# A change to a kernel

A Trainium2 kernel in raw Bass. Each change is traced through the code before it is run; then its result is given, and at the end why.

## The inputs

From the reference program:

~~~python
D_MODEL = 1024
BATCH = 1
SEQ = 256
DEPTH = 1
GRID_W = 64
CTX_LEN = 256
N_MIXERS = 2
MIXER_NA = 0
MIXER_CONV = 1
N_HEADS = 16
HEAD_DIM = D_MODEL // N_HEADS
WIN_ROWS = 8
WIN_COLS = 16
CONV_WIDTH = 31
N_EXPERTS = 32
TOP_K = 4
D_EXPERT = D_MODEL
SWIGLU_LIMIT = 7.0
SWIGLU_ALPHA = 1.702
EXPERT_BLOCK = 256
NORM_EPS = 1e-6
kernel_name = "hybrid_natten_conformer_moe_diffusion_block"
_drawn_inputs = setup_inputs
def setup_inputs(seed: int = 0) -> dict:
    key = jax.random.key(seed)
    ks = jax.random.split(key, 24)
    d, e, f = D_MODEL, N_EXPERTS, D_EXPERT
    n_na = len(range(MIXER_NA, DEPTH, N_MIXERS))
    n_conv = len(range(MIXER_CONV, DEPTH, N_MIXERS))
    nrm = lambda k, shp, s: jax.random.normal(k, shp, jnp.float32) * s
    return {
        'x': nrm(ks[0], (BATCH, SEQ, d), 1.0),
        'c': nrm(ks[1], (BATCH, d), 1.0),
        'ctx': nrm(ks[2], (BATCH, CTX_LEN, d), 1.0),
        'c_ctx': nrm(ks[3], (d,), 1.0),
        'w_ada': nrm(ks[4], (DEPTH, d, 6 * d), 0.5 * d ** -0.5),
        'b_ada': nrm(ks[5], (DEPTH, 6 * d), 0.01),
        'norm_g': 1.0 + nrm(ks[6], (DEPTH, 4, d), 0.1),
        'w_qkv': nrm(ks[7], (n_na, d, 3 * d), d ** -0.5),
        'w_o': nrm(ks[8], (n_na, d, d), d ** -0.5),
        'rpb': nrm(ks[9], (n_na, N_HEADS, 2 * WIN_ROWS - 1, 2 * WIN_COLS - 1), 0.1),
        'w_pw1': nrm(ks[10], (n_conv, d, 2 * d), d ** -0.5),
        'b_pw1': nrm(ks[11], (n_conv, 2 * d), 0.01),
        'w_dw': nrm(ks[12], (n_conv, CONV_WIDTH, d), CONV_WIDTH ** -0.5),
        'b_dw': nrm(ks[13], (n_conv, d), 0.01),
        'cn_g': 1.0 + nrm(ks[14], (n_conv, d), 0.1),
        'cn_b': nrm(ks[15], (n_conv, d), 0.01),
        'w_pw2': nrm(ks[16], (n_conv, d, d), d ** -0.5),
        'b_pw2': nrm(ks[17], (n_conv, d), 0.01),
        'w_router': nrm(ks[18], (DEPTH, d, e), d ** -0.5),
        'b_router': nrm(ks[19], (DEPTH, e), 0.01),
        'w_gu': nrm(ks[20], (DEPTH, e, d, 2 * f), d ** -0.5),
        'b_gu': nrm(ks[21], (DEPTH, e, 2 * f), 0.01),
        'w_down': nrm(ks[22], (DEPTH, e, f, d), f ** -0.5),
        'b_down': nrm(ks[23], (DEPTH, e, d), 0.01),
    }
def setup_inputs(seed=0):
    import zlib
    import numpy as np
    out = dict(_drawn_inputs(seed))
    spreads = {}
    factors = {'rpb': 3.64, 'b_router': 2.826, 'b_gu': 8.0, 'b_down': 8.0}
    for name, (base, spread) in spreads.items():
        noise = np.random.default_rng([zlib.crc32(name.encode()), seed]).standard_normal(out[name].shape)
        drawn = base * np.exp(spread * noise) if base else spread * noise
        out[name] = __import__('jax').numpy.asarray(drawn.astype(out[name].dtype))
    for name, factor in factors.items():
        out[name] = (out[name] * factor).astype(out[name].dtype)
    return out
~~~

## The kernel

This version passes the check below. Parts that the changes do not touch are left out, as marked.

~~~python
from contextlib import ExitStack
import concourse.bass as bass
from concourse import mybir
F32 = mybir.dt.float32
BF16 = mybir.dt.bfloat16
I32 = mybir.dt.int32
U32 = mybir.dt.uint32
ALU = mybir.AluOpType
ACT = mybir.ActivationFunctionType
AX = mybir.AxisListType
P = 128
D = 1024
KC = D // P
SEQ = 256
CTX = 256
TT = SEQ // P
TA = (SEQ + CTX) // P
KEYS = SEQ + CTX
HEADS = 16
HD = D // HEADS
GRID_W = 64
WIN_ROWS, WIN_COLS = 8, 16
RPB_R, RPB_C = 2 * WIN_ROWS - 1, 2 * WIN_COLS - 1
ROWS = SEQ // GRID_W
BROWS = ROWS + 2
E = 32
TOPK = 4
EPS = 1e-6
LIMIT = 7.0
ALPHA = 1.702
MASKED = -1e30
SLOTS = 64
BANK = 512
GU = 2 * D
UC = D // P
RING = 4
def build(nc, x, c_cols, ctx, w_ada, b_ada_cols, b_ada, norm_cols, norm_g, w_qkv, w_o, rpb,
          w_router, b_router, w_gu, b_gu, w_down, b_down, out):
    with ExitStack() as stack:
        def sb(name, shape, dt=F32):
            return stack.enter_context(nc.sbuf_tensor(name, shape, dt))
        def sem(name):
            return stack.enter_context(nc.semaphore(name))
        psum = stack.enter_context(nc.psum_tensor("psum", [P, 8, BANK], F32))
        warena = sb("warena", [P, 3 * KC * D])
        gu_slot = [warena[:, k * GU:(k + 1) * GU] for k in range(KC)]
        dn0 = KC * GU
        down_slot = [warena[:, dn0 + f * D:dn0 + (f + 1) * D] for f in range(KC)]
        ada_slot = gu_slot
        q_words = KC * BANK
        qkv_at = [dn0, dn0 + q_words] + [b * q_words for b in range(4)]
        qkv_blk = [warena[:, a:a + q_words].rearrange("p (k n) -> p k n", k=KC) for a in qkv_at]
        bias0 = 3 * KC * D - HEADS * BROWS * GRID_W
        bias = warena[:, bias0:].rearrange("p (h r w) -> p h r w", h=HEADS, r=BROWS)
        bada_rows = warena[:, bias0 - D:bias0]
        wo_sb = warena[:, 0:KC * D].rearrange("p (k n) -> p k n", k=KC)
        parena = sb("parena", [P, 14 * D])
        hT = parena[:, 0:4 * D].rearrange("p (k n) -> p k n", k=KC)
        xn = parena[:, 4 * D:8 * D].rearrange("p (t n) -> p t n", t=TA)
        kT = parena[:, 4 * D:8 * D].rearrange("p (k n) -> p k n", k=KC)
        v_sb = parena[:, 8 * D:12 * D].rearrange("p (t n) -> p t n", t=TA)
        qT = parena[:, 12 * D:14 * D].rearrange("p (k n) -> p k n", k=KC)
        oT = parena[:, 2 * D:4 * D].rearrange("p (k n) -> p k n", k=KC)
        acc = parena[:, 4 * D:6 * D].rearrange("p (t n) -> p t n", t=TT)
        h2T = parena[:, 6 * D:8 * D].rearrange("p (k n) -> p k n", k=KC)
        square = parena[:, 8 * D:9 * D]
        scaled = parena[:, 9 * D:11 * D].rearrange("p (t n) -> p t n", t=TT)
        bd_sb = parena[0:E, 11 * D:12 * D]
        eq, geq = (parena[:, 12 * D + i * 256:12 * D + (i + 1) * 256]
                   .rearrange("p (t k e) -> p t k e", t=TT, k=TOPK) for i in range(2))
        x_sb = sb("x_sb", [P, TT, D])
        h2 = sb("h2", [P, TT, D])
        ctx_sb = h2
        ring2 = h2[:].rearrange("p t n -> p (t n)")
        g2_row = sb("g2_row", [P, D])
        work = sb("work", [P, 6 * D])
        g1_row, sh2_row, a2_row = (work[:, i * D:(i + 1) * D] for i in range(3))
        ada_acc = work[:, 3 * D:4 * D]
        ada_rows = work[:, 3 * D:3 * D + BANK]
        ring = [ring2[:, 0:D], ring2[:, D:2 * D], work[:, 4 * D:5 * D], work[:, 5 * D:6 * D]]
        probs = [work[:, (3 + i) * D:(4 + i) * D].rearrange("p (t n) -> p t n", t=TT) for i in range(2)]
        probsT = [a.rearrange("p (k n) -> p k n", k=TA) for a in (work[:, 5 * D:6 * D], parena[:, 0:D])]
        xg_sb, gate_sb, up_sb, sig_sb, hid_sb, y_sb = (work[:, i * BANK:(i + 1) * BANK] for i in range(6))
        xgT, hidT = (work[:, i * BANK:(i + 1) * BANK].rearrange("p (c h s) -> p c h s", c=KC // 2, h=2)
                     for i in (6, 7))
        sel = work[:, 8 * BANK:8 * BANK + TT * SLOTS].rearrange("p (t s) -> p t s", t=TT)
        sel_gate = work[:, 9 * BANK:9 * BANK + TT * 2 * SLOTS].rearrange("p (t c s) -> p t c s", t=TT, c=2)
        selT = work[:, 10 * BANK:10 * BANK + SEQ]
        bgu_raw = ring2[0:3 * E, :]
        bgu3 = sb("bgu3", [3 * E, GU], BF16)
        expert_no = sb("expert_no", [3 * E, 1])
        pick = sb("pick", [3 * E, SLOTS], BF16)
# ... lines 93 to 96 left out
        before = sb("before", [P, P])
        ones = sb("ones", [P, P])
        slot_no = sb("slot_no", [P, SEQ])
        c_sb = sb("c_sb", [P, KC, 2])
        csig = sb("csig", [P, KC, 2])
# ... lines 102 to 104 left out
        ada = sb("ada", [P, 2 * KC, 2])
        a1 = sb("a1", [P, KC, 2])
        ss = sb("ss", [P, 12])
        var = sb("var", [P, 12])
        std = sb("std", [P, 12])
        rstd = sb("rstd", [P, 12])
        negmax = sb("negmax", [P, HEADS, TT])
        psumexp = sb("psumexp", [P, HEADS, TT])
        rsum = sb("rsum", [P, HEADS, TT])
        logits = parena[:, 13 * D + SEQ:13 * D + SEQ + TT * E].rearrange("p (t e) -> p t e", t=TT)
        top8 = sb("top8", [P, TT, 8])
        idx8 = sb("idx8", [P, TT, 8], U32)
        idxf = sb("idxf", [P, TT, 8])
        ntop = sb("ntop", [P, TT])
        e4 = sb("e4", [P, TT, TOPK])
        e4s = sb("e4s", [P, TT])
        e4r = sb("e4r", [P, TT])
        g4 = sb("g4", [P, TT, TOPK])
        member = parena[:, 13 * D + 2 * SEQ:13 * D + 2 * SEQ + TT * E].rearrange("p (t e) -> p t e", t=TT)
        gates = sb("gates", [P, TT, E])
        gatesT = parena[0:E, 13 * D:13 * D + SEQ]
        pos = sb("pos", [P, TT, E])
        nblk = sb("nblk", [1, E])
        one_row = sb("one_row", [1, E])
        cum = sb("cum", [1, E + 1])
        first_block = sb("first_block", [1, E + 1], I32)
        x_in, ctx_in, consts_in, tables_in, rows_in, bias_in, wo_in, out_done = (
            sem(n) for n in ("x_in", "ctx_in", "consts_in", "tables_in", "rows_in", "bias_in", "wo_in", "out_done"))
        ada_in = [sem(f"ada_in{k}") for k in range(KC)]
        qkv_in = [sem(f"qkv_in{b}") for b in range(6)]
        ring_in = [sem(f"ring_in{r}") for r in range(RING)]
        bada_in, bdown_in = sem("bada_in"), sem("bdown_in")
        const_ready, bias_masked = sem("const_ready"), sem("bias_masked")
        csig_ready, silu_ready = sem("csig_ready"), sem("silu_ready")
        squares, vars_ready, std_ready, rstd_ready, xn_ready = (
            sem(n) for n in ("squares", "vars_ready", "std_ready", "rstd_ready", "xn_ready"))
        ada_used, ada_ready, a1_ready = sem("ada_used"), sem("ada_ready"), sem("a1_ready")
        xT_ps, hT_dve, hT_act = sem("xT_ps"), sem("hT_dve"), sem("hT_act")
        proj_ps, proj_sb = sem("proj_ps"), sem("proj_sb")
        ada_step, ada_sum_ps, rows_ready = sem("ada_step"), sem("ada_sum_ps"), sem("rows_ready")
        scores_ps, negmax_ready, probs_ready = sem("scores_ps"), sem("negmax_ready"), sem("probs_ready")
        probsT_ps, probsT_sb, pv_ps, rsum_ready = (
            sem(n) for n in ("probsT_ps", "probsT_sb", "pv_ps", "rsum_ready"))
        oT_ready, attn_out_ps, norm_ready = sem("oT_ready"), sem("attn_out_ps"), sem("norm_ready")
        bgu_in, bgu_step, adaT_ps, ada_rows_ps, ada_rows_sb = (
            sem(n) for n in ("bgu_in", "bgu_step", "adaT_ps", "ada_rows_ps", "ada_rows_sb"))
        res_step, x1_ready, h2_ready = sem("res_step"), sem("x1_ready"), sem("h2_ready")
        h2T_ps, h2T_dve, h2T_act, logits_ps = sem("h2T_ps"), sem("h2T_dve"), sem("h2T_act"), sem("logits_ps")
        route_step = sem("route_step")
        route, top_exp, member_ready, gates_ready, pos_ps = (
            sem(n) for n in ("route", "top_exp", "member_ready", "gates_ready", "pos_ps"))
        gatesT_ps, gatesT_sb, bdown_ps, blocks_ready = (
            sem(n) for n in ("gatesT_ps", "gatesT_sb", "bdown_ps", "blocks_ready"))
        gu_in = [sem(f"gu_in{k}") for k in range(KC)]
        down_in = [sem(f"down_in{k}") for k in range(KC // 2)]
        slots_used, sel_ready, selT_ps, selT_sb = (
            sem(n) for n in ("slots_used", "sel_ready", "selT_ps", "selT_sb"))
        xg_ps, xg_sb_ready, gu_ps, swiglu, sig_ready = (
            sem(n) for n in ("xg_ps", "xg_sb_ready", "gu_ps", "swiglu", "sig_ready"))
        xgT_ps, xgT_sb, hidT_ps, hidT_sb = (sem(n) for n in ("xgT_ps", "xgT_sb", "hidT_ps", "hidT_sb"))
        y_ps, y_ready, comb_ps, comb_taken = (
            sem(n) for n in ("y_ps", "y_ready", "comb_ps", "comb_taken"))
        fin_step, fin_ready = sem("fin_step"), sem("fin_ready")
        block = stack.enter_context(nc.Block())
        N_CONST = 12
        USES = KC + KC // 2
        COUNTED = USES - 2
        XG, TURN, GATE, UP, YB, COMB, SELB = 0, 1, 2, 3, 4, 5, 7
        def expert_slot_dma(sp, s, e):
            if s < KC:
                src = w_gu[bass.ds(e, 1), s * P:(s + 1) * P, :].rearrange("o p n -> (o p) n")
                sp.dma_start(gu_slot[s], src).then_inc(gu_in[s], 16)
            else:
                f = s - KC
                src = w_down[bass.ds(e, 1), 2 * f * P:2 * (f + 1) * P, :].rearrange("o (c p) n -> (o p) c n", c=2)
                dst = warena[:, dn0 + 2 * f * D:dn0 + 2 * (f + 1) * D].rearrange("p (c n) -> p c n", c=2)
                sp.dma_start(dst, src).then_inc(down_in[f], 16)
        @block.sync
        def _(sp):
            sp.dma_start(c_sb[:], c_cols).then_inc(consts_in, 16)
            sp.dma_start(bac[:], b_ada_cols).then_inc(consts_in, 16)
            sp.dma_start(ng0[:], norm_cols).then_inc(consts_in, 16)
            sp.dma_start(x_sb[:], x[0].rearrange("(t p) n -> p t n", p=P)).then_inc(x_in, 16)
            sp.dma_start(ctx_sb[:], ctx[0].rearrange("(t p) n -> p t n", p=P)).then_inc(ctx_in, 16)
            for k in range(KC):
                sp.dma_start(ada_slot[k], w_ada[0, k * P:(k + 1) * P, 0:2 * D]).then_inc(ada_in[k], 16)
            wq = w_qkv[0].rearrange("(k p) n -> p k n", p=P)
            for b in range(6):
                if b >= 2:
                    sp.wait_ge(ada_used, 2 * (b - 1))
                sp.dma_start(qkv_blk[b], wq[:, :, b * BANK:(b + 1) * BANK]).then_inc(qkv_in[b], 16)
            sp.wait_ge(proj_ps, 8)
            for i in range(4):
                sp.dma_start(bada_rows[32 * i:32 * i + 1, :], b_ada[0:1, (2 + i) * D:(3 + i) * D]).then_inc(bada_in, 16)
            for a in range(2):
                for r in range(BROWS):
                    row = WIN_ROWS - 1 - 2 - a + r
                    src = bass.AP(tensor=rpb.tensor, offset=row * RPB_C + WIN_COLS - 1 - (GRID_W - 1),
                                  ap=[[1, GRID_W], [RPB_R * RPB_C, HEADS], [1, GRID_W]])
                    sp.dma_start(bias[GRID_W * a:GRID_W * (a + 1), :, r, :], src).then_inc(bias_in, 16)
            sp.dma_start(wr_sb[:], w_router[0].rearrange("(k p) e -> p k e", p=P)).then_inc(tables_in, 16)
            sp.dma_start(br_sb[:], b_router.to_broadcast([P, E])).then_inc(tables_in, 16)
            sp.wait_ge(proj_ps, 16)
            sp.dma_start(wo_sb, w_o[0].rearrange("(k p) n -> p k n", p=P)).then_inc(wo_in, 16)
            sp.wait_ge(proj_ps, 24)
            for s in range(4, KC):
                expert_slot_dma(sp, s, 0)
            sp.wait_ge(rows_ready, 4)
            for part in range(3):
                sp.dma_start(bgu_raw[part * E:(part + 1) * E, :], b_gu).then_inc(bgu_in, 16)
            sp.wait_ge(scores_ps, HEADS)
            for s in range(KC, USES):
                expert_slot_dma(sp, s, 0)
            sp.wait_ge(attn_out_ps, TT)
            sp.dma_start(bd_sb, b_down[0]).then_inc(bdown_in, 16)
            for s in range(4):
                expert_slot_dma(sp, s, 0)
            sp.wait_ge(blocks_ready, 1)
            with sp.Fori(1, E) as e:
                done = sp.value_load(first_block[0:1, bass.ds(e, 1)], min_val=1, max_val=4 * E)
                for s in range(USES):
                    if s == KC - 1:
                        sp.wait_ge(gu_ps, 2 * done)
                    elif s == USES - 1:
                        sp.wait_ge(y_ps, done)
                    else:
                        sp.wait_ge(slots_used, COUNTED * done + (s + 1 if s < KC else s))
                    expert_slot_dma(sp, s, e)
            for t in range(TT):
                sp.wait_ge(fin_ready, t + 1)
                sp.dma_start(out[0, t * P:(t + 1) * P, :], h2[:, t, :]).then_inc(out_done, 16)
            sp.wait_ge(out_done, 16 * TT)
        @block.gpsimd
        def _(pool):
            made = 0
            def make(ins):
                nonlocal made
                made += 1
                ins.then_inc(const_ready, 1)
                pool.wait_ge(const_ready, made)
# ... lines 245 to 263 left out
            for i in range(4 * KC):
# ... lines 265 to 267 left out
                if i >= RING:
                    last = i - RING
                    pool.wait_ge(ada_step, (KC + 1) * (last // KC) + last % KC + 1)
                pool.dma_start(ring[i % RING], w_ada[0, k * P:(k + 1) * P, (2 + cb) * D:(3 + cb) * D]) \
                    .then_inc(ring_in[i % RING], 16)
# ... lines 273 to 288 left out
            split = 0
            def part_of(ins):
                nonlocal split
                split += 1
                ins.then_inc(bgu_step, 1)
                pool.wait_ge(bgu_step, split)
# ... lines 295 to 302 left out
        def _(pe):
# ... lines 304 to 316 left out
            for k in range(KC):
                if k >= 4:
                    pe.wait_ge(hT_dve if k % 2 == 0 else hT_act, k // 2 - 1)
                for t in range(TA):
                    mm = pe.transpose(psum[:, k % 4, t * P:(t + 1) * P], xn[:, t, k * P:(k + 1) * P], ident[:])
                mm.then_inc(xT_ps, 1)
            def ada_sum(cb):
                pe.wait_ge(ada_step, (KC + 1) * (cb + 1))
                if cb >= 1:
                    pe.wait_ge(rows_ready, cb)
                for h in range(2):
                    mm = pe.matmul(psum[:, 6 + h, :], ones[:], ada_acc[:, h * BANK:(h + 1) * BANK],
                                   start=True, stop=True)
                mm.then_inc(ada_sum_ps, 1)
            pe.wait_ge(hT_dve, KC // 2)
            pe.wait_ge(hT_act, KC // 2)
            for n in range(24):
# ... lines 334 to 351 left out
                if n in (13, 16, 19, 22):
                    ada_sum((13, 16, 19, 22).index(n))
            def scores(h):
                j, r = h // 2, HD * (h % 2)
                if h < 2:
# ... lines 357 to 367 left out
                mm.then_inc(scores_ps, 1)
            def turn_probs(h):
                pe.wait_ge(norm_ready, h + 1)
                if h >= 1:
                    pe.wait_ge(probsT_sb, h)
                for k in range(TA):
                    for t in range(TT):
                        o = (k % 2) * SEQ + t * P
                        mm = pe.transpose(psum[:, 4 + k // 2, o:o + P], probs[h % 2][:, t, k * P:(k + 1) * P], ident[:])
                mm.then_inc(probsT_ps, 1)
            def values(j):
                pe.wait_ge(probsT_sb, 2 * j + 2)
                if j < 2:
                    pe.wait_ge(rows_ready, 4)
                else:
                    pe.wait_ge(oT_ready, j - 1)
                for k in range(TA):
                    for o in range(2):
                        h = 2 * j + o
                        mm = pe.matmul(psum[o * HD:(o + 1) * HD, 6 + j % 2, 0:SEQ], v_sb[:, k, h * HD:(h + 1) * HD],
                                       probsT[o][:, k, :], start=(k == 0), stop=(k == TA - 1))
                mm.then_inc(pv_ps, 1)
# ... lines 390 to 405 left out
            for k in range(KC):
                if k >= 4:
                    pe.wait_ge(h2T_dve if k % 2 == 0 else h2T_act, k // 2 - 1)
                for t in range(TT):
                    mm = pe.transpose(psum[:, k % 4, t * P:(t + 1) * P], h2[:, t, k * P:(k + 1) * P], ident[:])
# ... lines 411 to 414 left out
            for t in range(TT):
                for k in range(KC):
                    mm = pe.matmul(psum[:, 4, t * E:(t + 1) * E], h2T[:, k, t * P:(t + 1) * P], wr_sb[:, k, :],
                                   start=(k == 0), stop=(k == KC - 1))
            mm.then_inc(logits_ps, 1)
            pe.wait_ge(member_ready, TT)
            pe.matmul(psum[:, 5, 0:E], before[:], member[:, 0, :], start=True, stop=True)
            pe.matmul(psum[:, 5, E:2 * E], ones[:], member[:, 0, :], start=True, stop=False)
            pe.matmul(psum[:, 5, E:2 * E], before[:], member[:, 1, :], start=False, stop=True)
            pe.matmul(psum[:, 5, 2 * E:3 * E], ones[:], member[:, 0, :], start=True, stop=False)
            pe.matmul(psum[:, 5, 2 * E:3 * E], ones[:], member[:, 1, :], start=False, stop=True).then_inc(pos_ps, 1)
            pe.wait_ge(gates_ready, TT)
            for t in range(TT):
# ... lines 428 to 431 left out
            for t in range(TT):
                for h in range(2):
                    mm = pe.matmul(psum[:, 2 * t + h, :], gatesT[:, t * P:(t + 1) * P],
                                   bd_sb[:, h * BANK:(h + 1) * BANK], start=True, stop=True)
            mm.then_inc(bdown_ps, 1)
            def combine(g, n):
                t, h = n // 2, n % 2
                if n == 0:
                    pe.wait_ge(y_ready, g + 1)
                    pe.wait_ge(selT_sb, g + 1)
                pe.wait_ge(comb_taken, 4 * g + n + 3)
                half = slice(h * SLOTS, (h + 1) * SLOTS)
                pe.matmul(psum[:, COMB + h, :], selT[half, t * P:(t + 1) * P], y_sb[half, :],
                          start=True, stop=True).then_inc(comb_ps, 1)
            pe.wait_ge(blocks_ready, 1)
            pe.wait_ge(bgu_step, 6)
            pe.wait_ge(comb_taken, 4)
            with pe.Fori(0, E) as e:
                g_first = pe.value_load(first_block[0:1, bass.ds(e, 1)], min_val=0, max_val=4 * E)
                g_end = pe.value_load(first_block[0:1, bass.ds(e + 1, 1)], min_val=1, max_val=4 * E)
                with pe.Fori(g_first, g_end) as g:
                    pe.wait_ge(sel_ready, g + 1)
                    pe.wait_ge(selT_sb, g + 1)
                    for t in range(TT):
                        mm = pe.transpose(psum[:, SELB, t * P:(t + 1) * P],
                                          sel_gate[:, t].rearrange("p c s -> p (c s)"), ident[:])
                    mm.then_inc(selT_ps, 1)
                    for t in range(TT):
                        for h in range(2):
                            mm = pe.matmul(psum[h * SLOTS:(h + 1) * SLOTS, XG, :], sel[:, t, :],
                                           h2[:, t, h * BANK:(h + 1) * BANK], start=(t == 0), stop=(t == TT - 1))
                    mm.then_inc(xg_ps, 1)
                    combine(g, 0)
# ... lines 465 to 467 left out
                    mm.then_inc(xgT_ps, 1)
                    combine(g, 1)
                    for b in range(2):
                        for h in range(2):
                            c0 = b * D + h * BANK
                            pe.matmul(psum[h * SLOTS:(h + 1) * SLOTS, GATE + b, :], pick[:], bgu3[:, c0:c0 + BANK],
                                      start=True, stop=False)
                    pe.wait_ge(xgT_sb, g + 1)
                    for k in range(KC):
                        pe.wait_ge(gu_in[k], 16 * e + 16)
                        for b in range(2):
                            for h in range(2):
                                c0 = b * D + h * BANK
                                mm = pe.matmul(psum[h * SLOTS:(h + 1) * SLOTS, GATE + b, :], xgT[:, k % 4, k // 4, :],
                                               gu_slot[k][:, c0:c0 + BANK], start=False, stop=(k == KC - 1))
                            if k == KC - 1:
                                mm.then_inc(gu_ps, 1)
                        if k < KC - 1:
                            mm.then_inc(slots_used, 1)
                    combine(g, 2)
                    combine(g, 3)
                    pe.wait_ge(swiglu, 4 * g + 4)
                    for c in range(KC // 2):
                        mm = pe.transpose(psum[:, TURN, c * P:(c + 1) * P], hid_sb[:, c * P:(c + 1) * P], ident[:])
                    mm.then_inc(hidT_ps, 1)
                    pe.wait_ge(hidT_sb, g + 1)
                    for f in range(KC):
                        if f % 2 == 0:
                            pe.wait_ge(down_in[f // 2], 16 * e + 16)
                        for h in range(2):
                            mm = pe.matmul(psum[h * SLOTS:(h + 1) * SLOTS, YB, :], hidT[:, f % 4, f // 4, :],
                                           down_slot[f][:, h * BANK:(h + 1) * BANK],
                                           start=(f == 0), stop=(f == KC - 1))
                        if f == KC - 1:
                            mm.then_inc(y_ps, 1)
                        elif f % 2 == 1:
                            mm.then_inc(slots_used, 1)
            total = pe.value_load(first_block[0:1, E:E + 1], min_val=1, max_val=4 * E)
            for n in range(4):
                combine(total, n)
        @block.scalar
        def _(act):
            act.wait_ge(consts_in, 48)
            act.activation(csig[:], c_sb[:], ACT.Sigmoid).then_inc(csig_ready, 1)
            for t in range(TA):
                if t == 0:
                    act.wait_ge(x_in, 16)
                if t == TT:
                    act.wait_ge(ctx_in, 16)
                src = x_sb[:, t, :] if t < TT else ctx_sb[:, t - TT, :]
                if t > 0:
                    act.wait_ge(squares, t)
                act.activation(square, src, ACT.Square, accum_out=ss[:, t:t + 1]).then_inc(squares, 1)
            def deviation(n, lo, hi):
                act.wait_ge(vars_ready, n)
                act.activation(std[:, lo:hi], var[:, lo:hi], ACT.Sqrt).then_inc(std_ready, 1)
# ... lines 524 to 532 left out
            for n in range(24):
# ... lines 534 to 541 left out
                ins.then_inc(proj_sb, 1)
            def take_heads(j):
                act.wait_ge(pv_ps, j + 1)
                act.copy(oT[:, j, :], psum[:, 6 + j % 2, 0:SEQ]).then_inc(oT_ready, 1)
            for h in range(HEADS):
                act.wait_ge(negmax_ready, h + 1)
# ... lines 548 to 564 left out
            for t in range(TT):
                act.wait_ge(x1_ready, t + 1)
                act.wait_ge(squares, TA + 2 + t)
                act.activation(square, x_sb[:, t, :], ACT.Square, accum_out=ss[:, 6 + t:7 + t]).then_inc(squares, 1)
            deviation(3, 6, 8)
            for k in range(1, KC, 2):
                act.wait_ge(h2T_ps, k + 1)
                act.copy(h2T[:, k, :], psum[:, k % 4, 0:SEQ]).then_inc(h2T_act, 1)
            act.wait_ge(route, 1)
            for t in range(TT):
# ... lines 575 to 578 left out
            with act.Fori(0, E) as e:
                g_first = act.value_load(first_block[0:1, bass.ds(e, 1)], min_val=0, max_val=4 * E)
                g_end = act.value_load(first_block[0:1, bass.ds(e + 1, 1)], min_val=1, max_val=4 * E)
                with act.Fori(g_first, g_end) as g:
# ... lines 583 to 589 left out
                    act.copy(hidT, turned).then_inc(hidT_sb, 1)
                    act.wait_ge(y_ps, g + 1)
                    act.copy(y_sb, psum[:, YB, :]).then_inc(y_ready, 1)
            for t in range(TT):
                act.wait_ge(fin_step, t + 1)
                act.wait_ge(squares, TA + 4 + t)
                act.activation(square, acc[:, t, :], ACT.Square, accum_out=ss[:, 8 + t:9 + t]).then_inc(squares, 1)
            deviation(4, 8, 10)
        @block.vector
        def _(dve):
            def inverse_deviation(n, n_squares, lo, hi):
                dve.wait_ge(squares, n_squares)
                dve.tensor_scalar(var[:, lo:hi], ss[:, lo:hi], 1.0 / D, EPS, ALU.mult, ALU.add).then_inc(vars_ready, 1)
                dve.wait_ge(std_ready, n)
                dve.reciprocal(rstd[:, lo:hi], std[:, lo:hi]).then_inc(rstd_ready, 1)
                dve.wait_ge(rstd_ready, n)
# ... lines 606 to 610 left out
            for t in range(TA):
                src = x_sb[:, t, :] if t < TT else ctx_sb[:, t - TT, :]
                dve.tensor_scalar(xn[:, t, :], src, rstd[:, t:t + 1], None, ALU.mult).then_inc(xn_ready, 1)
            dve.wait_ge(ada_used, KC)
            dve.tensor_copy(ada_rows, psum[:, 4, :]).then_inc(ada_rows_sb, 1)
# ... lines 616 to 689 left out
            for t in range(TT):
# ... lines 691 to 693 left out
                dve.wait_ge(res_step, t + 1)
                dve.tensor_tensor(x_sb[:, t, :], scaled[:, t, :], x_sb[:, t, :], ALU.add).then_inc(x1_ready, 1)
            inverse_deviation(3, TA + 4, 6, 8)
            dve.wait_ge(bgu_step, 6)
            for t in range(TT):
# ... lines 699 to 701 left out
                dve.wait_ge(res_step, TT + t + 1)
                dve.tensor_tensor(h2[:, t, :], scaled[:, t, :], sh2_row, ALU.add).then_inc(h2_ready, 1)
            for k in range(0, KC, 2):
                dve.wait_ge(h2T_ps, k + 1)
                dve.tensor_copy(h2T[:, k, :], psum[:, k % 4, 0:SEQ]).then_inc(h2T_dve, 1)
            steps = [1]
            def routed(ins):
                steps[0] += 1
                ins.then_inc(route_step, 1)
                dve.wait_ge(route_step, steps[0] - 1)
            dve.wait_ge(logits_ps, 1)
            dve.wait_ge(tables_in, 32)
            routed(dve.tensor_tensor(logits, psum[:, 4, 0:TT * E].rearrange("p (t e) -> p t e", t=TT),
# ... lines 715 to 735 left out
            routed(dve.scalar_tensor_tensor(out=pos[:], in0=psum[:, 5, 0:TT * E].rearrange("p (t e) -> p t e", t=TT),
                                            scalar=1.0, in1=member, op0=ALU.add, op1=ALU.mult))
            routed(dve.tensor_scalar(pos[:], pos[:], -1.0, None, ALU.add))
            counts = psum[0:1, 5, 2 * E:3 * E]
            routed(dve.tensor_scalar(nblk[:], counts, float(SLOTS), 1.0, ALU.is_gt, ALU.add))
            for more in range(2, SEQ // SLOTS):
                routed(dve.scalar_tensor_tensor(out=nblk[:], in0=counts, scalar=float(more * SLOTS), in1=nblk[:],
                                                op0=ALU.is_gt, op1=ALU.add))
            routed(dve.memset(one_row[:], 1.0))
            routed(dve.memset(cum[:, 0:1], 0.0))
            routed(dve.tensor_tensor_scan(cum[:, 1:E + 1], one_row[:], nblk[:], 0.0, ALU.mult, ALU.add))
            routed(dve.tensor_copy(first_block[:], cum[:]))
            dve.wait_ge(gatesT_ps, 1)
            dve.tensor_copy(gatesT, psum[0:E, 6, 0:SEQ]).then_inc(gatesT_sb, 1)
            dve.memset(y_sb, 0.0).then_inc(y_ready, 1)
            dve.memset(selT, 0.0).then_inc(selT_sb, 1)
            dve.memset(one_row[:], 1.0).then_inc(slots_used, COUNTED)
            dve.wait_ge(bdown_ps, 1)
            for t in range(TT):
                for h in range(2):
                    dve.tensor_copy(acc[:, t, h * BANK:(h + 1) * BANK], psum[:, 2 * t + h, :]).then_inc(comb_taken, 1)
            dve.wait_ge(comb_taken, 4)
            dve.wait_ge(selT_sb, 1)
            dve.wait_ge(y_ready, 1)
            dve.wait_ge(route_step, steps[0] - 1)
            dve.memset(one_row[:], 1.0).then_inc(blocks_ready, 1)
            def add_rows(g, part):
                for n in part:
                    t, h = n // 2, n % 2
                    a = acc[:, t, h * BANK:(h + 1) * BANK]
                    dve.wait_ge(comb_ps, 4 * g + n + 1)
                    dve.wait_ge(comb_taken, 4 * g + n + 1)
                    dve.tensor_tensor(a, psum[:, COMB + h, :], a, ALU.add).then_inc(comb_taken, 1)
            with dve.Fori(0, E) as e:
                g_first = dve.value_load(first_block[0:1, bass.ds(e, 1)], min_val=0, max_val=4 * E)
                g_end = dve.value_load(first_block[0:1, bass.ds(e + 1, 1)], min_val=1, max_val=4 * E)
                with dve.Fori(g_first, g_end) as g:
# ... lines 773 to 780 left out
                    dve.tensor_scalar(pick[:], expert_no[:].to_broadcast([3 * E, SLOTS]),
                                      slot_no[0:3 * E, bass.ds(e, 1)], None, ALU.is_equal).then_inc(sel_ready, 1)
                    add_rows(g, (0, 1))
                    dve.wait_ge(gu_ps, 2 * g + 1)
                    dve.tensor_scalar(gate_sb, psum[:, GATE, :], LIMIT, None, ALU.min).then_inc(swiglu, 1)
                    dve.wait_ge(gu_ps, 2 * g + 2)
                    dve.tensor_scalar(up_sb, psum[:, UP, :], LIMIT, -LIMIT, ALU.min, ALU.max).then_inc(swiglu, 1)
                    dve.wait_ge(sig_ready, g + 1)
# ... lines 789 to 792 left out
                    add_rows(g, (2, 3))
                    dve.wait_ge(selT_ps, g + 1)
                    dve.tensor_copy(selT, psum[:, SELB, 0:SEQ]).then_inc(selT_sb, 1)
            total = dve.value_load(first_block[0:1, E:E + 1], min_val=1, max_val=4 * E)
            add_rows(total, range(4))
# ... lines 798 to 801 left out
            for t in range(TT):
                dve.scalar_tensor_tensor(out=acc[:, t, :], in0=acc[:, t, :], scalar=rstd[:, 8 + t:9 + t],
                                         in1=g2_row[:], op0=ALU.mult, op1=ALU.mult).then_inc(fin_step, 1)
                dve.wait_ge(fin_step, TT + t + 1)
                dve.tensor_tensor(h2[:, t, :], acc[:, t, :], x_sb[:, t, :], ALU.add).then_inc(fin_ready, 1)
def kernel(**inputs):
    import numpy as np
    import concourse.bacc as bacc
    from concourse.bass_utils import run_bass_kernel_spmd as run
    a = {n: np.asarray(v) for n, v in inputs.items()}
    def cols(v):
        return np.ascontiguousarray(np.moveaxis(v.reshape(v.shape[:-1] + (-1, P)), -1, 0))
    host = {
# ... lines 815 to 834 left out
    for name, v in host.items():
        arrays[f"in_{name}"] = np.ascontiguousarray(v)
        args.append(nc.dram_tensor(f"in_{name}", v.shape, F32, kind="ExternalInput").ap())
    out = nc.dram_tensor("out_0", (1, SEQ, D), F32, kind="ExternalOutput").ap()
# ... lines 839 to 842 left out
~~~

## The check

Each version is built for the chip and then run in the instruction-level simulator with its race detector on. The run must end, and the outputs must be finite and agree with the reference within bounds. A version can fail by a data race, a semaphore race, a deadlock, NaN or inf, wrong values, a read of memory that it has not written, or a refusal by the build. The simulator fills memory that was never written with NaN and refuses most reads of bytes that still belong to an earlier tile.

## Change 1, to the kernel above

~~~diff
--- before.py
+++ after.py
@@ -32,6 +32,8 @@
 SLOTS = 64
 BANK = 512
 GU = 2 * D
+UNIT = GU
+UNITS = 12
 UC = D // P
 RING = 4
 def build(nc, x, c_cols, ctx, w_ada, b_ada_cols, b_ada, norm_cols, norm_g, w_qkv, w_o, rpb,
@@ -42,11 +44,9 @@
         def sem(name):
             return stack.enter_context(nc.semaphore(name))
         psum = stack.enter_context(nc.psum_tensor("psum", [P, 8, BANK], F32))
-        warena = sb("warena", [P, 3 * KC * D])
-        gu_slot = [warena[:, k * GU:(k + 1) * GU] for k in range(KC)]
-        dn0 = KC * GU
-        down_slot = [warena[:, dn0 + f * D:dn0 + (f + 1) * D] for f in range(KC)]
-        ada_slot = gu_slot
+        warena = sb("warena", [P, 2 * 6 * UNIT])
+        dn0 = KC * UNIT
+        ada_slot = [warena[:, k * UNIT:(k + 1) * UNIT] for k in range(KC)]
         q_words = KC * BANK
         qkv_at = [dn0, dn0 + q_words] + [b * q_words for b in range(4)]
         qkv_blk = [warena[:, a:a + q_words].rearrange("p (k n) -> p k n", k=KC) for a in qkv_at]
@@ -61,12 +61,10 @@
         v_sb = parena[:, 8 * D:12 * D].rearrange("p (t n) -> p t n", t=TA)
         qT = parena[:, 12 * D:14 * D].rearrange("p (k n) -> p k n", k=KC)
         oT = parena[:, 2 * D:4 * D].rearrange("p (k n) -> p k n", k=KC)
-        acc = parena[:, 4 * D:6 * D].rearrange("p (t n) -> p t n", t=TT)
-        h2T = parena[:, 6 * D:8 * D].rearrange("p (k n) -> p k n", k=KC)
-        square = parena[:, 8 * D:9 * D]
-        scaled = parena[:, 9 * D:11 * D].rearrange("p (t n) -> p t n", t=TT)
-        bd_sb = parena[0:E, 11 * D:12 * D]
-        eq, geq = (parena[:, 12 * D + i * 256:12 * D + (i + 1) * 256]
+        acc = parena[:, 12 * D:14 * D].rearrange("p (t n) -> p t n", t=TT)
+        h2T = parena[:, 2 * D:4 * D].rearrange("p (k n) -> p k n", k=KC)
+        bd_sb = parena[0:E, 12 * D:13 * D]
+        eq, geq = (parena[:, 13 * D + i * 256:13 * D + (i + 1) * 256]
                    .rearrange("p (t k e) -> p t k e", t=TT, k=TOPK) for i in range(2))
         x_sb = sb("x_sb", [P, TT, D])
         h2 = sb("h2", [P, TT, D])
@@ -79,6 +77,8 @@
         ada_rows = work[:, 3 * D:3 * D + BANK]
         ring = [ring2[:, 0:D], ring2[:, D:2 * D], work[:, 4 * D:5 * D], work[:, 5 * D:6 * D]]
         probs = [work[:, (3 + i) * D:(4 + i) * D].rearrange("p (t n) -> p t n", t=TT) for i in range(2)]
+        square = work[:, 5 * D:6 * D]
+        scaled = work[:, 3 * D:5 * D].rearrange("p (t n) -> p t n", t=TT)
         probsT = [a.rearrange("p (k n) -> p k n", k=TA) for a in (work[:, 5 * D:6 * D], parena[:, 0:D])]
         xg_sb, gate_sb, up_sb, sig_sb, hid_sb, y_sb = (work[:, i * BANK:(i + 1) * BANK] for i in range(6))
         xgT, hidT = (work[:, i * BANK:(i + 1) * BANK].rearrange("p (c h s) -> p c h s", c=KC // 2, h=2)
@@ -111,7 +111,7 @@
         negmax = sb("negmax", [P, HEADS, TT])
         psumexp = sb("psumexp", [P, HEADS, TT])
         rsum = sb("rsum", [P, HEADS, TT])
-        logits = parena[:, 13 * D + SEQ:13 * D + SEQ + TT * E].rearrange("p (t e) -> p t e", t=TT)
+        logits = parena[:, 13 * D + 768:13 * D + 768 + TT * E].rearrange("p (t e) -> p t e", t=TT)
         top8 = sb("top8", [P, TT, 8])
         idx8 = sb("idx8", [P, TT, 8], U32)
         idxf = sb("idxf", [P, TT, 8])
@@ -120,9 +120,9 @@
         e4s = sb("e4s", [P, TT])
         e4r = sb("e4r", [P, TT])
         g4 = sb("g4", [P, TT, TOPK])
-        member = parena[:, 13 * D + 2 * SEQ:13 * D + 2 * SEQ + TT * E].rearrange("p (t e) -> p t e", t=TT)
+        member = parena[:, 13 * D + 896:13 * D + 896 + TT * E].rearrange("p (t e) -> p t e", t=TT)
         gates = sb("gates", [P, TT, E])
-        gatesT = parena[0:E, 13 * D:13 * D + SEQ]
+        gatesT = parena[0:E, 13 * D + 512:13 * D + 512 + SEQ]
         pos = sb("pos", [P, TT, E])
         nblk = sb("nblk", [1, E])
         one_row = sb("one_row", [1, E])
@@ -155,10 +155,9 @@
             sem(n) for n in ("route", "top_exp", "member_ready", "gates_ready", "pos_ps"))
         gatesT_ps, gatesT_sb, bdown_ps, blocks_ready = (
             sem(n) for n in ("gatesT_ps", "gatesT_sb", "bdown_ps", "blocks_ready"))
-        gu_in = [sem(f"gu_in{k}") for k in range(KC)]
-        down_in = [sem(f"down_in{k}") for k in range(KC // 2)]
-        slots_used, sel_ready, selT_ps, selT_sb = (
-            sem(n) for n in ("slots_used", "sel_ready", "selT_ps", "selT_sb"))
+        unit_in = [sem(f"unit_in{u}") for u in range(UNITS)]
+        units_used, sel_ready, selT_ps, selT_sb = (
+            sem(n) for n in ("units_used", "sel_ready", "selT_ps", "selT_sb"))
         xg_ps, xg_sb_ready, gu_ps, swiglu, sig_ready = (
             sem(n) for n in ("xg_ps", "xg_sb_ready", "gu_ps", "swiglu", "sig_ready"))
         xgT_ps, xgT_sb, hidT_ps, hidT_sb = (sem(n) for n in ("xgT_ps", "xgT_sb", "hidT_ps", "hidT_sb"))
@@ -167,18 +166,30 @@
         fin_step, fin_ready = sem("fin_step"), sem("fin_ready")
         block = stack.enter_context(nc.Block())
         N_CONST = 12
-        USES = KC + KC // 2
-        COUNTED = USES - 2
+        COUNTED = UNITS - 2
         XG, TURN, GATE, UP, YB, COMB, SELB = 0, 1, 2, 3, 4, 5, 7
-        def expert_slot_dma(sp, s, e):
-            if s < KC:
-                src = w_gu[bass.ds(e, 1), s * P:(s + 1) * P, :].rearrange("o p n -> (o p) n")
-                sp.dma_start(gu_slot[s], src).then_inc(gu_in[s], 16)
+        def unit_at(third, u):
+            third, n = (third + u // 6) % 3, u % 6
+            arena = parena if third == 2 else warena
+            base = 0 if third == 2 else third * 6 * UNIT
+            return arena[:, base + n * UNIT:base + (n + 1) * UNIT]
+        def load_unit(sp, e, third, u):
+            ex = bass.ds(e, 1)
+            if u < KC:
+                src = w_gu[ex, u * P:(u + 1) * P, :].rearrange("o p n -> (o p) n")
+                dst = unit_at(third, u)
             else:
-                f = s - KC
-                src = w_down[bass.ds(e, 1), 2 * f * P:2 * (f + 1) * P, :].rearrange("o (c p) n -> (o p) c n", c=2)
-                dst = warena[:, dn0 + 2 * f * D:dn0 + 2 * (f + 1) * D].rearrange("p (c n) -> p c n", c=2)
-                sp.dma_start(dst, src).then_inc(down_in[f], 16)
+                f = 2 * (u - KC)
+                src = w_down[ex, f * P:(f + 2) * P, :].rearrange("o (c p) n -> (o p) c n", c=2)
+                dst = unit_at(third, u).rearrange("p (c n) -> p c n", c=2)
+            sp.dma_start(dst, src).then_inc(unit_in[u], 16)
+        def wait_unit_used(sp, u, blocks):
+            if u == KC - 1:
+                sp.wait_ge(gu_ps, 2 * blocks)
+            elif u == UNITS - 1:
+                sp.wait_ge(y_ps, blocks)
+            else:
+                sp.wait_ge(units_used, COUNTED * blocks + (u + 1 if u < KC else u))
         @block.sync
         def _(sp):
             sp.dma_start(c_sb[:], c_cols).then_inc(consts_in, 16)
@@ -207,29 +218,41 @@
             sp.wait_ge(proj_ps, 16)
             sp.dma_start(wo_sb, w_o[0].rearrange("(k p) n -> p k n", p=P)).then_inc(wo_in, 16)
             sp.wait_ge(proj_ps, 24)
-            for s in range(4, KC):
-                expert_slot_dma(sp, s, 0)
+            for u in range(4, KC):
+                load_unit(sp, 0, 0, u)
             sp.wait_ge(rows_ready, 4)
             for part in range(3):
                 sp.dma_start(bgu_raw[part * E:(part + 1) * E, :], b_gu).then_inc(bgu_in, 16)
             sp.wait_ge(scores_ps, HEADS)
-            for s in range(KC, USES):
-                expert_slot_dma(sp, s, 0)
+            for u in range(KC, UNITS):
+                load_unit(sp, 0, 0, u)
             sp.wait_ge(attn_out_ps, TT)
             sp.dma_start(bd_sb, b_down[0]).then_inc(bdown_in, 16)
-            for s in range(4):
-                expert_slot_dma(sp, s, 0)
+            for u in range(4):
+                load_unit(sp, 0, 0, u)
+            for u in (0, 2, 3, 4, 5, 1):
+                if u == 1:
+                    sp.wait_ge(logits_ps, 1)
+                sp.wait_ge(unit_in[u], 16)
+                load_unit(sp, 1, 2, u)
+            def load_expert(e, third, units):
+                before_last = sp.value_load(first_block[0:1, bass.ds(e - 1, 1)], min_val=0, max_val=4 * E)
+                last = sp.value_load(first_block[0:1, bass.ds(e, 1)], min_val=1, max_val=4 * E)
+                for u in units:
+                    if u < 6:
+                        wait_unit_used(sp, u + 6, before_last)
+                    else:
+                        wait_unit_used(sp, u - 6, last)
+                    sp.wait_ge(unit_in[u], landed)
+                    load_unit(sp, e, third, u)
+                sp.reg_add(landed, landed, 16)
+            landed = sp.alloc_register("landed")
+            sp.reg_mov(landed, 16)
             sp.wait_ge(blocks_ready, 1)
-            with sp.Fori(1, E) as e:
-                done = sp.value_load(first_block[0:1, bass.ds(e, 1)], min_val=1, max_val=4 * E)
-                for s in range(USES):
-                    if s == KC - 1:
-                        sp.wait_ge(gu_ps, 2 * done)
-                    elif s == USES - 1:
-                        sp.wait_ge(y_ps, done)
-                    else:
-                        sp.wait_ge(slots_used, COUNTED * done + (s + 1 if s < KC else s))
-                    expert_slot_dma(sp, s, e)
+            load_expert(1, 2, range(6, UNITS))
+            with sp.Fori(0, (E - 2) // 3) as i:
+                for r in range(3):
+                    load_expert(sp.snap(3 * i + 2 + r), 2 * (2 + r) % 3, range(UNITS))
             for t in range(TT):
                 sp.wait_ge(fin_ready, t + 1)
                 sp.dma_start(out[0, t * P:(t + 1) * P, :], h2[:, t, :]).then_inc(out_done, 16)
@@ -446,7 +469,8 @@
             pe.wait_ge(blocks_ready, 1)
             pe.wait_ge(bgu_step, 6)
             pe.wait_ge(comb_taken, 4)
-            with pe.Fori(0, E) as e:
+            def expert(e, third):
+                unit = [unit_at(third, u) for u in range(UNITS)]
                 g_first = pe.value_load(first_block[0:1, bass.ds(e, 1)], min_val=0, max_val=4 * E)
                 g_end = pe.value_load(first_block[0:1, bass.ds(e + 1, 1)], min_val=1, max_val=4 * E)
                 with pe.Fori(g_first, g_end) as g:
@@ -474,16 +498,16 @@
                                       start=True, stop=False)
                     pe.wait_ge(xgT_sb, g + 1)
                     for k in range(KC):
-                        pe.wait_ge(gu_in[k], 16 * e + 16)
+                        pe.wait_ge(unit_in[k], 16 * e + 16)
                         for b in range(2):
                             for h in range(2):
                                 c0 = b * D + h * BANK
                                 mm = pe.matmul(psum[h * SLOTS:(h + 1) * SLOTS, GATE + b, :], xgT[:, k % 4, k // 4, :],
-                                               gu_slot[k][:, c0:c0 + BANK], start=False, stop=(k == KC - 1))
+                                               unit[k][:, c0:c0 + BANK], start=False, stop=(k == KC - 1))
                             if k == KC - 1:
                                 mm.then_inc(gu_ps, 1)
                         if k < KC - 1:
-                            mm.then_inc(slots_used, 1)
+                            mm.then_inc(units_used, 1)
                     combine(g, 2)
                     combine(g, 3)
                     pe.wait_ge(swiglu, 4 * g + 4)
@@ -493,15 +517,20 @@
                     pe.wait_ge(hidT_sb, g + 1)
                     for f in range(KC):
                         if f % 2 == 0:
-                            pe.wait_ge(down_in[f // 2], 16 * e + 16)
+                            pe.wait_ge(unit_in[KC + f // 2], 16 * e + 16)
                         for h in range(2):
                             mm = pe.matmul(psum[h * SLOTS:(h + 1) * SLOTS, YB, :], hidT[:, f % 4, f // 4, :],
-                                           down_slot[f][:, h * BANK:(h + 1) * BANK],
+                                           unit[KC + f // 2][:, (f % 2) * D + h * BANK:(f % 2) * D + (h + 1) * BANK],
                                            start=(f == 0), stop=(f == KC - 1))
                         if f == KC - 1:
                             mm.then_inc(y_ps, 1)
                         elif f % 2 == 1:
-                            mm.then_inc(slots_used, 1)
+                            mm.then_inc(units_used, 1)
+            with pe.Fori(0, E // 3) as i:
+                for r in range(3):
+                    expert(pe.snap(3 * i + r), 2 * r % 3)
+            for e in range(E - E % 3, E):
+                expert(e, 2 * e % 3)
             total = pe.value_load(first_block[0:1, E:E + 1], min_val=1, max_val=4 * E)
             for n in range(4):
                 combine(total, n)
@@ -749,7 +778,7 @@
             dve.tensor_copy(gatesT, psum[0:E, 6, 0:SEQ]).then_inc(gatesT_sb, 1)
             dve.memset(y_sb, 0.0).then_inc(y_ready, 1)
             dve.memset(selT, 0.0).then_inc(selT_sb, 1)
-            dve.memset(one_row[:], 1.0).then_inc(slots_used, COUNTED)
+            dve.memset(one_row[:], 1.0).then_inc(units_used, COUNTED)
             dve.wait_ge(bdown_ps, 1)
             for t in range(TT):
                 for h in range(2):
~~~

### Trace

1. Hunks in order.
- Constants: `UNIT` = 2048 words, `UNITS` = 12.
- `warena` becomes `2 * 6 * UNIT`; the slot lists go, `dn0 = KC * UNIT`.
- `parena`: `acc` to 12D:14D, `h2T` to 2D:4D, `bd_sb` to 12D:13D, `eq`/`geq` to 13D.
- `square` to `work` 5D:6D, `scaled` to `work` 3D:5D.
- `logits`, `member`, `gatesT` move within 13D:14D.
- Semaphores: `unit_in` (12) and `units_used` replace `gu_in`, `down_in`, `slots_used`.
- Helpers `unit_at`, `load_unit`, `wait_unit_used`.
- Sync queue: expert 1's first half is loaded early into `parena`; then `load_expert` with register `landed`.
- PE: `expert(e, third)`, a loop of three and a tail.
- DVE: its seed increment is renamed.

2. Sizes. `2 * 6 * UNIT` = 24576 = 24D, equal to `3 * KC * D`; `dn0` = 16D as before. The semaphore count is 8 + 4 = 12 both ways. No new tensor is allocated.

3. Unit placement. Thirds are `warena` 0:12D, `warena` 12D:24D and `parena` 0:12D. Expert 0 (third 0) has unit u at 2D·u, the old layout. Expert 1 (third 2): units 0–5 in `parena`, 6–11 in `warena` 0:12D. Expert 2 (third 1): 0–5 in `warena` 12D:24D, 6–11 in `parena`. Expert 3 is back at third 0. So a first half replaces the second half of e-2, and a second half replaces the first half of e-1. In `load_expert`, `u < 6` waits for `u + 6` with `first_block[e-1]`, the blocks through e-2; otherwise `u - 6` with `first_block[e]`, the blocks through e-1. These match the holders.

4. Do the two sides agree on thirds? Sync: `2 * (2 + r) % 3` gives 1, 0, 2 for e = 2, 3, 4, and `Fori(0, 10)` reaches e = 31. PE: `2 * r % 3` gives 0, 2, 1 for e = 0, 1, 2 through 29; the tail gives 30 → 0 and 31 → 2. Sync's e = 30 has r = 1 → 0, and e = 31 has r = 2 → 2. They agree.

5. Usage counts. A block increments `units_used` for units 0–6 (7) and for f = 1, 3, 5 (3): 10 = `COUNTED`, plus DVE's seed 10. After unit u of block B the value is 10B + u + 1 for u < 7, and 10B + 8, 9, 10 for units 8, 9, 10, as `u + 1 if u < KC else u` asks. Unit 7 uses `gu_ps` at 2B, and unit 11 uses `y_ps` at B. For e = 2 with one block each, unit 0 waits for unit 6 at 10 + 7 = 17, raised by block 0. Increments sit on the matmul, and an odd f finishes both rows of a down unit.

6. Can two loads of one unit overlap on a semaphore? Before expert 1's early half comes `wait_ge(unit_in[u], 16)`. `load_expert(1, …)` waits 16 on units 6–11, then `landed` is 32. Expert 2 waits 32, and expert 31 waits 496 and raises 512. PE waits `16 * e + 16`, 512 at e = 31. The Trainium skill's DMA page says two in-flight DMAs on one semaphore can meet a wait early; each load here is issued only after the prior full count. Whether `wait_ge` accepts the register itself cannot be judged from the printed lines; the same register is moved, added and waited on by one engine.

7. Early loads into `parena` 0:12D follow `attn_out_ps >= TT`. Unit 0 covers `hT`/`probsT[1]`, units 2–3 cover `xn`/`kT`, and units 4–5 cover `v_sb`. Their readers are matmuls before the attention output; the skill's TensorE page states that matmuls complete in program order. Unit 1 covers 2D:4D, the new `h2T`. Is it still read? `if u == 1: sp.wait_ge(logits_ps, 1)` follows the last read, and the skipped position puts it last. `h2T` overwrites `oT` only after `h2T_ps`, behind the attention output. No later buffer remains below 12D: `acc`, `square`, `scaled` and `bd_sb` all left.

8. Does that `logits_ps` wait stall something logits needs? `wr_sb`, `br_sb`, `bgu_raw` and `bd_sb` are all issued earlier on sync. `blocks_ready` needs nothing later. No cycle.

9. `acc` now covers `bd_sb` (12D:13D) and the routing scratch: `eq`/`geq` 13D+0:512, `gatesT` 512:768, `logits` 768:832, `member` 896:960. These are disjoint among themselves. The first `acc` write follows `dve.wait_ge(bdown_ps, 1)`, after PE's last read of `gatesT` and `bd_sb`; `pos_ps` precedes it on PE, so `member` is read by then. DVE's own reads go through `routed` or come before later `routed` steps, each of which waits for its own completion. `bd_sb` lands on `qT` after the attention output. Lines 773 to 780 are left out, so a later read of `member` cannot be excluded; the printed `pos` already encodes non-members as -1.

10. `square` over `work` 5D:6D is also `ring[3]`, `probsT[0]` and `selT` (5D:5D+256). At the start, ACT squares x and ctx while GpSimd fills the ring: a race? `ring[0]` and `ring[1]` are the two halves of `ctx_sb`, so GpSimd must be past the reads of both halves before i = 0 and i = 1, and i = 3 is behind them. The waiting lines 265 to 267 are left out. The `xn` writes consuming ctx follow the deviation, which follows the squares. For the attention squares, `probsT[0]` was last read by `values(7)`, before the attention output.

11. At the end, ACT's `square` overwrites `selT`: may PE still be combining? ACT waits `fin_step, t + 1`; the printed `TT + t + 1` places two increments earlier, in lines 798 to 801. Those follow `add_rows(total, range(4))`, whose waits take `comb_ps` through 4·total + 4. Every PE read of `selT` has therefore completed. Earlier, `memset(selT)` follows `inverse_deviation(3, TA + 4, …)`, hence the x1 squares.

12. `scaled` over 3D:5D is `probs`, `ada_acc`, `ring[2]`, then `xgT`, `hidT`, `sel`, `sel_gate`. Its first write uses attention output, after `turn_probs(15)`; the ada rows ended by n = 22. Its inputs `g1_row`, `sh2_row`, `a2_row` occupy 0:3D. Expert buffers are written after `h2_ready`, then `h2T_ps` and `logits_ps`, which separate DVE's last `scaled` read from them.

13. PE operands: `unit[KC + f // 2]` with offset `(f % 2) * D` addresses row f of the `(c n)` layout; f = 7 reads columns 1024:2048 of unit 11. Its semaphore wait at even f covers both halves.

14. Forecast: no fault found. The riskiest new access is the early load of unit 1 over `h2T`, closed by `sp.wait_ge(logits_ps, 1)`; next is `square` over `selT`, closed by the `comb_ps` waits in `add_rows(total, range(4))`. Remaining doubt lies in the omitted lines and in the register-valued wait. The version should pass.

Verdict before the run: it passes the check (chance of passing: 80 in 100).

### Result

The version passed the check.

## Why change 1 passed

A near version failed with a semaphore race:

~~~text
SemaphoreRace: PE (I-1491) waits for semaphore $180 unit_in0 >= 16, which can be met by SP (I-112) (incremented it to 16) and also by SP (I-116) (incremented it to 32): on hardware the wait may pass after either.
~~~

From that version to this one:

~~~diff
--- before.py
+++ after.py
@@ -234,4 +234,5 @@
                 if u == 1:
                     sp.wait_ge(logits_ps, 1)
+                sp.wait_ge(unit_in[u], 16)
                 load_unit(sp, 1, 2, u)
             def load_expert(e, third, units):
@@ -243,5 +244,9 @@
                     else:
                         wait_unit_used(sp, u - 6, last)
+                    sp.wait_ge(unit_in[u], landed)
                     load_unit(sp, e, third, u)
+                sp.reg_add(landed, landed, 16)
+            landed = sp.alloc_register("landed")
+            sp.reg_mov(landed, 16)
             sp.wait_ge(blocks_ready, 1)
             load_expert(1, 2, range(6, UNITS))
~~~

The riskiest point is that both halves of `warena` and `parena` now share one semaphore per unit number. Expert 0's unit 0 lands in `warena` 0:2D, and expert 1's unit 0 in `parena` 0:2D. Different memory means no buffer wait separates the two loads, yet both raise `unit_in[0]` by 16.

The near version lacked `sp.wait_ge(unit_in[u], 16)` before `load_unit(sp, 1, 2, u)`. The message names that pair: I-112 takes unit_in0 to 16, I-116 to 32, and PE's wait for 16 (`16 * e + 16` at e = 0) can be met by either. The rule is the checker's, from the message, and the Trainium skill's DMA page states the hardware side: increments of two in-flight DMAs on one semaphore mix, so a wait can pass before the first has landed.

The second hunk guards later experts in the same way. Expert 2's unit 6 waits only for expert 1's unit 0 to be used, which does not show that expert 1's unit 6 has landed; `sp.wait_ge(unit_in[u], landed)` does. `landed` is 16 for expert 1 and 496 for expert 31. A version lacking only this hunk: not run.

In the kernel before the change, a slot was reloaded only after PE had used that same slot, so its earlier load had landed.

The trace in hindsight. The forecast was right. Step 6 decided it: each load is issued only after the prior full count, 16 before expert 1's early half, then 16, 32, up to 496, with PE reading at 512 for e = 31. The recount agrees, as do the third sequence in step 4 and the usage counts in step 5.

Steps 9, 10 and 11 rested partly on left-out lines: any later read of `member`, GpSimd's wait before filling the ring, and two `fin_step` increments. The pass settles, for the simulator, those doubts and step 6's doubt about a register given to `wait_ge`.

To carry over. When loads that share a semaphore move to different buffers, so that a buffer-free wait no longer separates them, check that each load that a wait on that semaphore does not count is issued after that wait, or after the loads that the wait counts have reached their full count.
